# A change to a kernel

A Trainium2 kernel in raw Bass. Each change is traced through the code before it is run; then its result is given, and at the end why.

## The inputs

From the reference program:

~~~python
D_MODEL = 1024
BATCH = 1
SEQ = 512
DEPTH = 1
DEC_BATCH = 8
DEC_SEQ = 1
PAST_LEN = 4096
PAGE_SIZE = 128
D_POOL = D_MODEL // 2
D_RNN = D_MODEL - D_POOL
POOL_WINDOWS = (2, 4, 8, 16)
N_POOL_GROUPS = len(POOL_WINDOWS)
POOL_GROUP = D_POOL // N_POOL_GROUPS
POOL_BUF = max(POOL_WINDOWS) - 1
RNN_HEADS = 8
RNN_HEAD_DIM = D_RNN // RNN_HEADS
CONV_WIDTH = 4
LRU_C = 8.0
D_IN = D_POOL + 2 * D_RNN
N_MEM = 256
XA_HEADS = 4
XA_HEAD_DIM = D_MODEL // XA_HEADS
N_EXPERTS = 64
TOP_K = 8
N_EXPERT_GROUPS = 8
TOPK_GROUPS = 4
D_EXPERT = D_MODEL // 4
D_SHARED = D_EXPERT
ROUTED_SCALE = 2.5
MOE_BLOCK = 128
EPS = 1e-6
kernel_name = 'hybrid_pool_rglru_moe_step'
~~~

The reference program's inputs, by name, type and shape:

~~~text
x_prompt: float32 [1, 512, 1024]
x_sample: float32 [8, 1, 1024]
state_pool: float32 [1, 8, 15, 512]
state_conv: float32 [1, 8, 3, 512]
state_h: float32 [1, 8, 512]
cache_mem_k: float32 [1, 8, 256, 4, 256]
cache_mem_v: float32 [1, 8, 256, 4, 256]
mem_prompt: float32 [1, 256, 1024]
norm_mix: float32 [1, 1024]
w_in: float32 [1, 1024, 1536]
pool_w: float32 [1, 4, 128, 128]
pool_scale: float32 [1, 512]
conv_w: float32 [1, 4, 512]
conv_b: float32 [1, 512]
gate_a_w: float32 [1, 8, 64, 64]
gate_a_b: float32 [1, 512]
gate_x_w: float32 [1, 8, 64, 64]
gate_x_b: float32 [1, 512]
lru_lambda: float32 [1, 512]
norm_pool_out: float32 [1, 512]
norm_rnn_out: float32 [1, 512]
w_out: float32 [1, 1024, 1024]
norm_xattn: float32 [1, 1024]
norm_mem: float32 [1, 1024]
xa_wq: float32 [1, 1024, 1024]
xa_wk: float32 [1, 1024, 1024]
xa_wv: float32 [1, 1024, 1024]
xa_wo: float32 [1, 1024, 1024]
norm_ffn: float32 [1, 1024]
router_w: float32 [1, 1024, 64]
router_bias: float32 [1, 64]
exp_w_gate: float32 [1, 64, 1024, 256]
exp_w_up: float32 [1, 64, 1024, 256]
exp_w_down: float32 [1, 64, 256, 1024]
sh_w_gate: float32 [1, 1024, 256]
sh_w_up: float32 [1, 1024, 256]
sh_w_down: float32 [1, 256, 1024]
norm_final: float32 [1024]
~~~

## The kernel

This version passes the check below. Parts that the changes do not touch are left out, as marked.

~~~python
from contextlib import ExitStack
import concourse.bass as bass
from concourse import mybir
F32, I32, U32, BF16 = mybir.dt.float32, mybir.dt.int32, mybir.dt.uint32, mybir.dt.bfloat16
F32R = mybir.dt.float32r
ACT, ALU, AX = mybir.ActivationFunctionType, mybir.AluOpType, mybir.AxisListType
P = 128
D = 1024
KD = D // P
SEQ, DEC = 512, 8
NT = SEQ + DEC
HALF = NT // 2
# ... lines 13 to 15 left out
DP = D // 2
KP = DP // P
WINDOWS = (2, 4, 8, 16)
PBUF, CBUF = 15, 3
NMEM, MT = 256, 2
HEADS, HD = 4, 256
# ... lines 22 to 28 left out
HALF_K = KD // 2
SPLIT_RING = 3
# ... lines 31 to 40 left out
class Count:
    def __init__(self):
        self.n = {}
    def add(self, ins, sem, k=1):
        ins.then_inc(sem, k)
        self.n[id(sem)] = self.n.get(id(sem), 0) + k
        return sem, self.n[id(sem)]
class Products:
    def __init__(self, order, made, taken):
        self.names = [o[0] for o in order]
        self.no = {n: j for j, n in enumerate(self.names)}
        self.by = [o[1] for o in order]
        self.made, self.taken = made, taken
        self.at = [self.by[:j + 1].count(e) for j, e in enumerate(self.by)]
        self.began, self.sent = 0, dict.fromkeys(taken, 0)
        self.place, self.before, last, nxt = [], [], {}, 0
# ... lines 57 to 64 left out
    def begin(self, pe, name):
        j = self.no[name]
        assert j == self.began, (name, self.names[self.began])
        self.began += 1
        for e in self.taken:
            earlier = [i for i in self.before[j] if self.by[i] == e]
            if earlier:
                pe.wait_ge(self.taken[e], self.at[max(earlier)])
        return self.place[j]
    def made_by(self, ins):
        ins.then_inc(self.made, 1)
    def wait_made(self, eng, name):
        j = self.no[name]
        eng.wait_ge(self.made, j + 1)
        return self.place[j]
    def take(self, ins, name):
        j = self.no[name]
        e = self.by[j]
        self.sent[e] += 1
        assert self.sent[e] == self.at[j], name
        ins.then_inc(self.taken[e], 1)
        return self.taken[e], self.at[j]
    def wait_taken(self, eng, name):
        j = self.no[name]
        eng.wait_ge(self.taken[self.by[j]], self.at[j])
class SplitWeights:
    def __init__(self, J, names, weights, arrived, parts, hi_made, lo_made, half_used):
        self.J, self.names, self.weights, self.arrived, self.parts = J, names, weights, arrived, parts
        self.hi_made, self.lo_made, self.half_used = hi_made, lo_made, half_used
        self.units = 2 * len(names)
    def cut_hi(self, a, u):
        if u >= self.units:
            return
        if u in self.arrived:
            a.wait_ge(self.arrived[u], 16)
        old = u - SPLIT_RING
        if old >= 0 and old % 2:
            a.wait_ge(self.J.made, self.J.no[self.names[old // 2]] + 1)
        elif old >= 0:
            a.wait_ge(self.half_used, old // 2 + 1)
        a.copy(self.parts[:, u % SPLIT_RING, 0], self.weights(u // 2, u % 2)).then_inc(self.hi_made, 1)
    def cut_lo(self, v, u):
        if u >= self.units:
            return
        v.wait_ge(self.hi_made, u + 1)
        v.tensor_tensor(self.parts[:, u % SPLIT_RING, 1], self.weights(u // 2, u % 2),
                        self.parts[:, u % SPLIT_RING, 0].bitcast(F32), ALU.subtract).then_inc(self.lo_made, 1)
    def product(self, pe, pair, n, acts_hi, acts_lo, ready=None):
        p = self.J.begin(pe, self.names[n])
        for u in (2 * n, 2 * n + 1):
            pe.wait_ge(self.lo_made, u + 1)
            for j in range(HALF_K):
                k = (u % 2) * HALF_K + j
                if ready:
                    ready(k)
                hi, lo = self.parts[:, u % SPLIT_RING, 0, j, :], self.parts[:, u % SPLIT_RING, 1, j, :]
                for h in range(2):
                    cols = slice(h * HALF, (h + 1) * HALF)
                    for i, (w, x) in enumerate(((hi, acts_hi), (lo, acts_hi), (hi, acts_lo))):
                        ins = pe.matmul(pair[p][:, h, 0:HALF], w, x[:, k, cols], start=k == 0 and i == 0,
                                        stop=k == KD - 1 and i == 2)
            if u % 2 == 0:
                ins.then_inc(self.half_used, 1)
        self.J.made_by(ins)
def product_order():
    o = [(("xT", t), "dve") for t in range(NTT)] + [("par", "dve"), ("nb1", "dve"), ("sta", "dve")]
    o += [(("z", m), "act") for m in (4, 5, 6, 7, 8, 9, 10, 11)]
    for i in range(KP):
# ... lines 133 to 140 stand in the diff
        if n < len(STEPS):
            o.append((("s", *STEPS[n]), "act", 1))
        if n >= BEHIND:
# ... lines 144 to 147 left out
    o += [(("o", HEADS - 1, 0), "act", 1), ("sS", "act", 1), (("o", HEADS - 1, 1), "act", 1)]
    o += [("pS", "act", 1), ("oS", "act"), ("oST", "act", 1)]
    o += [(("x2", m), "dve") for m in range(KD)] + [("nb3", "dve")]
# ... lines 151 to 158 left out
def trunk(nc, x_prompt, x_sample, state_pool, state_conv, state_h, cache_mem_k, cache_mem_v, mem_prompt, norm_mix,
          w_in, pool_w, pool_scale, conv_w, conv_b, gate_a_w, gate_a_b, gate_x_w, gate_x_b, lru_lambda,
          norm_pool_out, norm_rnn_out, w_out, norm_xattn, norm_mem, xa_wq, xa_wk, xa_wv, xa_wo, norm_ffn, router_w,
# ... lines 162 to 164 left out
    with ExitStack() as ctx:
        def sb(name, shape, dt=F32):
            return ctx.enter_context(nc.sbuf_tensor(name, shape, dt))
        def sem(name):
            return ctx.enter_context(nc.semaphore(name))
        xT = sb("xT", [P, KD, NT])
# ... lines 171 to 179 stand in the diff
        with nc.sbuf_tensor("h1_lo", [P, KD, NT], F32R) as h1_lo, nc.sbuf_tensor("win_parts", [P, SPLIT_RING, 2, HALF_K, P], F32R) as win_parts:
# ... lines 181 to 186 stand in the diff
        regL = sb("regL", [P, 14640])
        par = sb("par", [P, NROWS])
        ident = sb("ident", [P, P])
        ones = sb("ones", [P, P])
        small = sb("small", [P, 160])
        def view(reg, at, *shape):
            n = 1
            for s in shape:
                n *= s
            v = reg[:, at:at + n]
            if len(shape) == 2:
                v = v.rearrange("p (a b) -> p a b", a=shape[0])
            elif len(shape) == 3:
                v = v.rearrange("p (a b c) -> p a b c", a=shape[0], b=shape[1])
            return v
# ... lines 202 to 212 left out
        w_in_v = [view(regA, KD * DP * j, KD, DP) for j in range(3)]
        xraw = view(regL, 6312, NTT, D)
        xsq = view(regL, 11432, D)
        htmp1, ytmp, htmp2 = view(regL, 11432, 2, NT), view(regL, 12552, 2, NT), view(regL, 8320, 2, NT)
        rawP, rawC, rawH = view(regL, 4232, DP), view(regL, 4232 + DP, DP), view(regL, 4232 + 2 * DP, DP)
        rawR = view(regL, 4232 + 3 * DP, P)
        uP = view(regL, 0, KP, PBUF + NT)
        uR = view(regL, 2140, KP, CBUF + NT)
        aT = view(regL, 2140, KP, NT)
        gT = view(regL, 4232, KP, NT)
        cT = view(regL, 6312, KP, NT)
        rT = view(regL, 8392, KP, NT)
        iT = view(regL, 10472, KP, NT)
        sqT = view(regL, 8392, KD, NT)
        stP = view(regL, 12552, KP, DEC, PBUF)
        stC = view(regL, 13032, KP, DEC, CBUF)
        stH = view(regL, 13128, KP, DEC)
        bdw = view(regL, 13160, 2, KP, P)
        hflat = hT[:, :, :].rearrange("p k n -> p (k n)")
        dT = hT[:, 0:KP, :]
        ptmp = [hflat[:, 2080 + 535 * j:2080 + 535 * (j + 1)] for j in range(2)]
        a2 = hflat[:, 3150:3670]
# ... lines 235 to 241 stand in the diff
        mT = view(regA, 2048, KD, NMEM)
        msq = view(regA, 2048, MT, D)
        Kt, Vt = view(regA, 4096, MT, D), view(regA, 6144, MT, D)
        qT = view(regL, 0, KD, NT)
        PT = view(regL, 4160, 2, MT, SEQ)
        kc = [view(regL, 6208 + 2048 * j, MT, D) for j in range(2)]
        kroom = [view(regB, 2048 * j, MT, D) for j in range(4)]
        kcache = kroom + kc + kroom[0:2]
        vspare = [view(regL, 10304, MT, D), view(regL, 12352, MT, D)]
        qb = view(regA, 8192, 2, D)
        pr = view(regA, 10240, 4, NMEM)
# ... lines 253 to 261 stand in the diff
        rw = view(regC, 6144, KD, NE)
        sco = view(regC, 6656, NTT, NE)
        bia = view(regC, 6976, NTT, NE)
        rbias = view(regC, 7296, NE)
        msk = view(regC, 7360, NTT, NE)
        gwt = view(regC, 7680, NTT, NE)
        rows = view(regL, 0, NTT, D)
        sA = view(regL, 5120, KF, NT)
# ... lines 270 to 305 left out
        yX = [view(regL, 0 + D * j, D) for j in range(RING)]
        WG = [view(regA, 0, 2, KD * FE), view(regA, 6144, 2, KD * FE), view(regB, 0, 2, KD * FE)]
        WD = [view(regA, 4096, KF, D), view(regA, 10240, KF, D), view(regB, 4096, KF, D)]
        yf = view(regA, 0, NTT, D)
        gfin = view(regC, 0, D)
        junk = view(regC, 1024, D)
        pair = [ctx.enter_context(nc.psum_tensor(f"pair{j}", [P, 2, 512], F32)) for j in range(3)]
        bank = [pair[j // 2][:, j % 2, :] for j in range(6)]
        pS = ctx.enter_context(nc.psum_tensor("pS", [P, 2, 512], F32))
        made, act_took, dve_took = sem("made"), sem("act_took"), sem("dve_took")
        J = Products(product_order(), made, {"act": act_took, "dve": dve_took})
        x_in, rows_in, states_in, mem_in = [sem(f"x_in{t}") for t in range(NTT)], sem("rows_in"), sem("states_in"), sem("mem_in")
        win_in = [sem(f"win_in{j}") for j in range(4)]
# ... lines 319 to 324 stand in the diff
        consts, bd_zero = sem("consts"), sem("bd_zero")
        dve_step, act_step, pool_step = sem("dve_step"), sem("act_step"), sem("pool_step")
        squares, ss_done, root, inverse, normed = sem("squares"), sem("ss_done"), sem("root"), sem("inverse"), sem("normed")
        mem_scaled, mem_ss, mem_inv = sem("mem_scaled"), sem("mem_ss"), sem("mem_inv")
        conv_done, lru_a, lru_s, lru_m2, lru_m, y_rnn, padded = (
            sem(s) for s in ("conv_done", "lru_a", "lru_s", "lru_m2", "lru_m", "y_rnn", "padded"))
        sp_ready, pooled, d_ready = sem("sp_ready"), sem("pooled"), sem("d_ready")
        stored = sem("stored")
        q_stored, qb_in, qb_used = sem("q_stored"), [sem("qb_in0"), sem("qb_in1")], sem("qb_used")
        kc_in, kb_in, v_in = [sem(f"kc_in{b}") for b in range(4, DEC)], sem("kb_in"), [sem(f"v_in{j}") for j in range(3)]
        kv_stored = sem("kv_stored")
        att_max, att_inv, att_norm = sem("att_max"), sem("att_inv"), sem("att_norm")
        s_max, s_exp, s_norm, s_score = sem("s_max"), sem("s_exp"), sem("s_norm"), sem("s_score")
        silu_done, gated, routed = sem("silu_done"), sem("gated"), sem("routed")
        h_stored, acc_ready, sums_landed, rows_left, clear = sem("h_stored"), sem("acc_ready"), sem("sums_landed"), sem("rows_left"), sem("clear")
        masked, row_table = sem("masked"), sem("row_table")
        wg_in, wd_in = [sem(f"wg_in{j}") for j in range(RING)], [sem(f"wd_in{j}") for j in range(RING)]
        onehot, counted, slots_made, summed, idx_ready = (sem(s) for s in ("onehot", "counted", "slots_made", "summed", "idx_ready"))
        sp_in, sp_exp, tab_ready = sem("sp_in"), sem("sp_exp"), sem("tab_ready")
        gath_in = [sem(f"gath_in{j}") for j in range(RING)]
        turned, turned_a, turned_d, gu_made, silu_b, act_b = (sem(s) for s in ("turned", "turned_a", "turned_d", "gu_made", "silu_b", "act_b"))
        at_made, at_taken, down_made, down_a, down_d, sidx_ready = (
            sem(s) for s in ("at_made", "at_taken", "down_made", "down_a", "down_d", "sidx_ready"))
        sco_ones = sem("sco_ones")
        fin_in = [sem(f"fin_in{t}") for t in range(NTT)]
        fin_ss, fin_root, fin_inv, fin_y, fin_g, sq_added = (sem(s) for s in ("fin_ss", "fin_root", "fin_inv", "fin_y", "fin_g", "sq_added"))
        z_order = [4, 5, 6, 7, 8, 9, 10, 11, 0, 1, 2, 3]
        wout_v, wq_v = view(regB, 0, KD, D), view(regC, 0, KD, D)
        Z = SplitWeights(J, [("z", m) for m in z_order],
                         lambda n, u: w_in_v[n // 4][:, u * HALF_K:(u + 1) * HALF_K, n % 4 * P:(n % 4 + 1) * P],
# ... lines 355 to 364 stand in the diff
            return eng.value_load(NI[0:1, 0:1].bitcast(I32), min_val=1, max_val=40)
        @block.sync
        def _(sp):
# ... lines 368 to 380 left out
            for j, c in enumerate((1, 2, 0)):
                if j == 0:
                    sp.dma_start(w_in_v[j][:, 0:4, :], win[:, 0:4, c * DP:(c + 1) * DP]).then_inc(win_in[3], 16)
                    sp.dma_start(w_in_v[j][:, 4:8, :], win[:, 4:8, c * DP:(c + 1) * DP]).then_inc(win_in[j], 16)
                else:
                    sp.dma_start(w_in_v[j], win[:, :, c * DP:(c + 1) * DP]).then_inc(win_in[j], 16)
# ... lines 387 to 393 left out
            sp.dma_start(wk_v, xa_wk.rearrange("o (k p) n -> p (o k) n", p=P)).then_inc(wk_in, 16)
            sp.dma_start(new_pool_s[0, :, 0:PBUF - 1, :], state_pool[0, :, 1:PBUF, :]).then_inc(stored, 16)
            sp.dma_start(new_conv_s[0, :, 0:CBUF - 1, :], state_conv[0, :, 1:CBUF, :]).then_inc(stored, 16)
            sp.wait_ge(made, J.no[("z", 7)] + 1)
            sp.dma_start(mraw, mem_prompt.rearrange("o (t p) d -> p (o t) d", p=P)).then_inc(mem_in, 16)
# ... lines 399 to 418 stand in the diff
            sp.wait_ge(made, J.no[("x1", KD - 1)] + 1)
            for b in range(4):
                sp.dma_start(kcache[b], ck[:, b]).then_inc(kb_in, 16)
            sp.wait_ge(kv_stored, 32)
# ... lines 423 to 430 left out
            sp.wait_ge(stored, 16 * 8)
            for b in range(DEC):
                if b >= 2:
                    sp.wait_ge(qb_used, b - 1)
# ... lines 435 to 442 left out
            sp.wait_ge(qb_used, DEC)
            sp.dma_start(view(regB, 0, KD, D), xa_wo.rearrange("o (k p) n -> p (o k) n", p=P)).then_inc(wo_in, 16)
            sp.wait_ge(made, J.no["oS"] + 1)
# ... lines 446 to 454 left out
            sp.wait_ge(made, J.no[("su", KF - 1)] + 1)
# ... lines 456 to 476 left out
            for t, (t0, n) in enumerate(TILES):
                sp.wait_ge(fin_y, t + 1)
                dst = y_prompt[0, t0:t0 + n, :] if t < TT else y_sample.rearrange("b o d -> b (o d)")
                sp.dma_start(dst, yf[0:n, t, :]).then_inc(stored, 16)
            sp.wait_ge(stored, 16 * 13)
        @block.gpsimd
        def _(pool):
# ... lines 484 to 498 left out
            for g, w in enumerate(WINDOWS):
                J.wait_taken(pool, ("z", g))
                if g == 0:
                    pool.wait_ge(made, J.no[("z", 3)] + 1)
                src, have, n = uP[:, g, 0:PBUF + SEQ], 1, 0
                while have < w:
                    last = 2 * have == w
                    lo = PBUF if last else 2 * have - 1
                    out = dT[:, g, 0:SEQ] if last else ptmp[n % 2][:, lo:PBUF + SEQ]
                    ins = pool.tensor_tensor(out, src[:, lo:PBUF + SEQ], src[:, lo - have:PBUF + SEQ - have], ALU.add)
                    if last:
                        ins.then_inc(pooled, 1)
                        pool.wait_ge(pooled, g + 1)
# ... lines 512 to 517 stand in the diff
            pool.affine_select(out=valid[:, TT:TT + 1], in_=valid[:, TT:TT + 1], compare_op=ALU.is_gt, fill=0.0,
                               base=DEC, pattern=[[0, 1]], channel_multiplier=-1).then_inc(consts, 1)
            pool.affine_select(out=low, in_=low, compare_op=ALU.is_gt, fill=0.0, base=0, pattern=[[1, P]],
                               channel_multiplier=-1).then_inc(consts, 1)
# ... lines 522 to 531 left out
            limit = pool.to_reg(NT - 1)
# ... lines 533 to 565 left out
        def _(a):
            c = Count()
            def rooted(width):
                n = c.n.get(id(root), 0)
                a.wait_ge(ss_done, n)
                a.wait_ge(inverse, n)
                c.add(a.activation(ssq, pS[:, 0, 0:5], ACT.Sqrt, bias=eps_c, scale=1.0 / width), root)
            def squared(out, x):
                c.add(a.activation(out, x, ACT.Square), squares)
# ... lines 575 to 582 left out
            def cut_norm(tmp, before, first=0, tiles=KD):
                for k in range(tiles):
                    a.wait_ge(h_made, before + k + 1)
                    a.copy(h_hi[:, first + k, :], tmp[:, k % 2, :]).then_inc(h_hi_made, 1)
# ... lines 587 to 596 left out
            for i in range(KP):
# ... lines 598 to 601 left out
                if i == 1:
# ... lines 603 to 605 left out
                    a.wait_ge(act_step, NTT + MT)
# ... lines 607 to 610 left out
            for i in range(KP):
                for what, out, bias in (("r", rT, "gate_a_b"), ("i", iT, "gate_x_b")):
                    p = J.wait_made(a, (what, i))
# ... lines 614 to 617 left out
            for q in range(2):
                p = J.wait_made(a, ("mT", q))
                for j in range(4):
                    k = 4 * q + j
                    cl = COL["norm_mem"] + k
                    ins = a.activation(mT[:, k, :], pair[p][:, j // 2, (j % 2) * NMEM:(j % 2 + 1) * NMEM], ACT.Copy,
                                       scale=par[:, cl:cl + 1])
                J.take(ins, ("mT", q))
            for g in range(KP):
                Z.cut_hi(a, 2 * (2 * KP + g) + 3)
                Z.cut_hi(a, 2 * (2 * KP + g) + 4)
                p = J.wait_made(a, ("z", g))
                J.take(a.copy(halves(uP[:, g, PBUF:PBUF + NT]), pair[p][:, :, 0:HALF]), ("z", g))
            p = J.wait_made(a, "st")
            a.copy(stO[0:CBUF + DEC, 0, :], pair[p][0:CBUF + DEC, 0, :])
            J.take(a.copy(stO[0:PBUF + DEC, 1, :], pair[p][0:PBUF + DEC, 1, :]), "st")
            a.wait_ge(conv_done, KP)
            a.wait_ge(sp_ready, 2)
            J.wait_taken(a, ("i", KP - 1))
            for i in range(KP):
# ... lines 638 to 654 stand in the diff
                J.take(a.activation(halves(dT[:, g, :]), pair[p][:, :, 0:HALF], ACT.Copy, scale=par[:, cl:cl + 1]), ("yp", g))
# ... lines 656 to 671 stand in the diff
            for m in range(KD):
                O.cut_hi(a, 2 * m + 3)
                O.cut_hi(a, 2 * m + 4)
# ... lines 675 to 681 stand in the diff
            Q.cut_hi(a, 2)
            for m in range(KD):
                Q.cut_hi(a, 2 * m + 3)
                Q.cut_hi(a, 2 * m + 4)
                p = J.wait_made(a, ("q", m))
                J.take(a.copy(halves(qT[:, m, :]), pair[p][:, :, 0:HALF]), ("q", m))
# ... lines 688 to 693 stand in the diff
            for n in range(len(STEPS) + BEHIND):
                if n < len(STEPS):
                    q = J.wait_made(a, ("s", *STEPS[n]))
                    r = n % 4
                    a.wait_ge(att_max, n + 1)
                    if n >= 4:
                        a.wait_ge(made, J.no[("pT", *STEPS[n - 4])] + 1)
                    J.take(a.activation(pr[:, r, :], bank[q][:, 0:NMEM], ACT.Exp, bias=nmax[:, r:r + 1],
# ... lines 702 to 706 left out
                if n >= BEHIND:
# ... lines 708 to 711 left out
                    J.take(a.copy(PT[:, h % 2, :, t * P:(t + 1) * P],
                                  bank[q][:, 0:NMEM].rearrange("p (m n) -> p m n", m=MT)), ("pT", h, t))
                    if h and t < 2:
                        out(h - 1, t)
            out(HEADS - 1, 0)
            q = J.wait_made(a, "sS")
            a.wait_ge(s_max, 1)
            J.take(a.activation(pSm[0:nb, :], bank[q][0:nb, 0:NMEM], ACT.Exp, bias=snm[0:nb, :], scale=SCALE,
                                accum_out=sss[0:nb, :]), "sS")
# ... lines 721 to 731 stand in the diff
            p = J.wait_made(a, "rt")
            a.wait_ge(sco_ones, 1)
            a.activation(sco[:, 0:TT, :], pair[p][:, 0, 0:TT * NE].rearrange("p (t e) -> p t e", t=TT), ACT.Sigmoid)
            J.take(a.activation(sco[0:DEC, TT, :], pair[p][0:DEC, 0, TT * NE:NTT * NE], ACT.Sigmoid), "rt")
            for t, (t0, n) in enumerate(TILES):
                p = J.wait_made(a, ("hR", t))
                J.take(a.copy(rows[0:n, t, :].rearrange("p (h n) -> p h n", h=2), pair[p][0:n, :, :]), ("hR", t))
            for m in range(KF):
                p = J.wait_made(a, ("sg", m))
                J.take(a.activation(halves(sA[:, m, :]), pair[p][:, :, 0:HALF], ACT.Silu), ("sg", m))
            a.wait_ge(h_stored, 16 * NTT)
            for t, (t0, n) in enumerate(TILES):
                p = J.wait_made(a, ("xR", t))
                J.take(a.copy(rows[0:n, t, :].rearrange("p (h n) -> p h n", h=2), pair[p][0:n, :, :]), ("xR", t))
# ... lines 746 to 753 left out
            def turn(b):
                a.wait_ge(turned, b + (1 + RING))
                a.copy(hX[:, 0:4, :].rearrange("p k n -> p (k n)"), pair[1][:, 0, 0:4 * SLOTS]).then_inc(turned_a, 1)
            def at(b):
                a.wait_ge(at_made, b + 1)
                a.copy(aX.rearrange("p k n -> p (k n)"), pair[0][:, 1, 0:KF * SLOTS]).then_inc(at_taken, 1)
# ... lines 760 to 775 left out
            for t, (t0, n) in enumerate(TILES):
# ... lines 777 to 779 left out
                a.activation(fin[0:n, 5 + t:6 + t], fin[0:n, t:t + 1], ACT.Sqrt, bias=eps_c[0:n, :], scale=1.0 / D).then_inc(fin_root, 1)
        @block.vector
        def _(v):
# ... lines 783 to 801 left out
            def apply_split(nb, src, tmp, lo, gain, before, first=0, tiles=KD):
                p = J.wait_made(v, nb)
                def leave(k):
                    v.wait_ge(h_hi_made, before + k + 1)
                    v.tensor_tensor(lo[:, first + k, :], tmp[:, k % 2, :], h_hi[:, first + k, :].bitcast(F32),
                                    ALU.subtract).then_inc(h_lo_made, 1)
                for k in range(tiles):
                    if k >= 2:
                        v.wait_ge(h_lo_made, before + k - 1)
# ... lines 811 to 816 left out
                v.wait_ge(h_made, before + tiles)
                J.take(v.tensor_copy(small[:, 100:101], small[:, 101:102]), nb)
            for t, (t0, n) in enumerate(TILES):
                p = J.wait_made(v, ("xT", t))
# ... lines 821 to 890 left out
            for i in range(KP):
# ... lines 892 to 894 left out
                v.wait_ge(*c.add(v.scalar_tensor_tensor(rT[:, i, :], a2, 1.0, rT[:, i, :], ALU.add, ALU.mult), lru_m2))
            v.wait_ge(lru_m, KP)
# ... lines 897 to 903 left out
            t2 = mark(v.tensor_tensor(stH, aT[:, :, SEQ:NT], stH, ALU.mult))
            t3 = [mark(v.tensor_tensor_scan(cT[:, i, 0:SEQ], aT[:, i, 0:SEQ], iT[:, i, 0:SEQ], 0.0, ALU.mult, ALU.add))
                  for i in range(KP)]
            v.wait_ge(*t2)
            step(v.tensor_tensor(cT[:, :, SEQ:NT], stH, iT[:, :, SEQ:NT], ALU.add))
# ... lines 909 to 911 left out
            O.cut_lo(v, 0)
            O.cut_lo(v, 1)
            apply_split("nbp", dT, ytmp, y_lo, "norm_pool_out", KD, 0, KP)
            inverted()
            O.cut_lo(v, 2)
            v.wait_ge(h_lo_made, KD + KP)
# ... lines 918 to 926 stand in the diff
                        c.add(v.tensor_tensor(sqT[:, 0, :], sqT[:, 0, :], sqT[:, m - 1, :], ALU.add), sq_added)
                    p = J.wait_made(v, (what, m))
                    J.take(v.tensor_tensor(halves(xT[:, m, :]), halves(xT[:, m, :]), pair[p][:, :, 0:HALF], ALU.add), (what, m))
            residual("x1", 2 * KP)
            inverted()
            Q.cut_lo(v, 0)
            Q.cut_lo(v, 1)
            apply_split("nb2", xT, htmp2, h2_lo, "norm_xattn", 2 * KD)
            Q.cut_lo(v, 2)
            for u in range(3, Q.units):
                Q.cut_lo(v, u)
            units = [(b, mt) for b in range(DEC) for mt in range(MT)]
            def scores(b, mt):
# ... lines 940 to 949 left out
                if mt == MT - 1:
                    ins.then_inc(qb_used, 1)
            v.wait_ge(stored, 16 * 8)
            v.memset(pad8, 0.0)
            for n in range(len(STEPS) + 1):
                if n < len(STEPS):
# ... lines 956 to 959 left out
                    step(v.tensor_reduce(amax[:, r:r + 1], bank[q][:, 0:NMEM], AX.X, ALU.max))
# ... lines 961 to 968 left out
            nb = DEC * HEADS
            q = J.wait_made(v, "sS")
            step(v.tensor_reduce(smx[0:nb, :], bank[q][0:nb, 0:NMEM], AX.X, ALU.max))
            c.add(v.tensor_scalar(snm[0:nb, :], smx[0:nb, :], -SCALE, None, ALU.mult), s_max)
# ... lines 973 to 980 stand in the diff
            def onehot_(b):
                e = v.value_load(ET[0:1, bass.ds(b, 1)].bitcast(I32), min_val=0, max_val=NE - 1)
                v.tensor_tensor(oneh, iots.unsqueeze(1).to_broadcast((P, NTT, SLOTS)),
# ... lines 984 to 988 left out
            def slots(r, b):
                v.wait_ge(slots_made, b + 1)
                v.tensor_reduce(sums[0:SLOTS, r, :], pS[0:SLOTS, 0, 0:6].rearrange("p (s c) -> p s c", s=2), AX.X,
# ... lines 992 to 1098 left out
            def down(r, b):
                v.wait_ge(down_made, b + (1 + RING))
                v.wait_ge(sidx_ready, b + 1)
                v.tensor_scalar(yX[r][0:SLOTS, 512:D], pair[2][0:SLOTS, 1, :], swl[0:SLOTS, r:r + 1], None, ALU.mult).then_inc(down_d, 1)
# ... lines 1103 to 1125 left out
        def _(pe):
            seen = {"squares": 0, "norms": 1}
            def project(name, weights, acts, ks, ready=None):
                p = J.begin(pe, name)
                for k in ks:
                    if ready:
                        ready(k)
                    for h in range(2):
                        ins = pe.matmul(pair[p][:, h, 0:HALF], weights(k), acts(k)[:, h * HALF:(h + 1) * HALF],
                                        start=k == ks[0], stop=k == ks[-1])
                J.made_by(ins)
            def sum_squares(k, sq, first, last, ready=None):
                if not ready:
                    seen["squares"] += 1
                if first:
                    pe.wait_ge(root, seen["norms"])
                    seen["norms"] += 1
                    pe.matmul(pS[:, 0, 0:NTT], ones[:, :], zero5, start=True, stop=False, skip_group_check=True)
                pe.wait_ge(*(ready or (squares, seen["squares"])))
                for t, (t0, n) in enumerate(TILES):
                    ins = pe.matmul(pS[0:n, 0, t:t + 1], sq[:, k, t0:t0 + n], ones[:, 0:1], start=False,
                                    stop=last and t == NTT - 1, skip_group_check=True)
                if last:
                    ins.then_inc(ss_done, 1)
            def spread(name):
                p = J.begin(pe, name)
                pe.wait_ge(inverse, seen["norms"])
# ... lines 1153 to 1188 left out
            for n in range(2 * KP):
                Z.product(pe, pair, n, h_hi, h1_lo, (lambda k: pe.wait_ge(h_lo_made, k + 1)) if n == 0 else None)
            pe.wait_ge(bd_in, 16 * 4)
            for i in range(KP):
                pe.wait_ge(conv_done, i + 1)
                for s, what in enumerate("ri"):
                    project((what, i), lambda k: bdw[:, s, i, :], lambda k: cT[:, i, :], range(1))
            pe.wait_ge(mem_scaled, MT)
            for q in range(2):
                p = J.begin(pe, ("mT", q))
                for j in range(4):
                    for t in range(MT):
# ... lines 1201 to 1203 left out
                J.made_by(ins)
            for n in range(2 * KP, 3 * KP):
                Z.product(pe, pair, n, h_hi, h1_lo)
            p = J.begin(pe, "st")
            J.wait_taken(pe, ("z", 3))
            for i in range(KP):
# ... lines 1210 to 1245 stand in the diff
                ins = pe.transpose(pair[p][0:1 + DEC, 0, i * P:(i + 1) * P], cT[:, i, SEQ - 1:NT], ident[:, :])
            J.made_by(ins)
            def into_residual(what, product):
                for m in range(KD):
                    product(m)
                added = KD - 2 if what == "x1" else 2 * (KD - 2)
                sum_squares(0, sqT, True, False, (sq_added, added))
                seen["squares"] += KD - 1
                sum_squares(KD - 1, sqT, False, True)
            into_residual("x1", lambda m: O.product(pe, pair, m, h_hi, y_lo,
                                                    (lambda k: pe.wait_ge(h_lo_made, KD + k + 1)) if m == 0 else None))
            spread("nb2")
            for n in range(KD):
                Q.product(pe, pair, n, h_hi, h2_lo, (lambda k: pe.wait_ge(h_lo_made, 2 * KD + k + 1)) if n == 0 else None)
            p = J.begin(pe, "qs")
            for k in range(KD):
                J.wait_taken(pe, ("q", k))
                ins = pe.transpose(pair[p][0:DEC, k // 4, (k % 4) * P:(k % 4 + 1) * P], qT[:, k, SEQ:NT], ident[:, :])
            J.made_by(ins)
            nb = DEC * HEADS
            def out(h, cc):
                q = J.begin(pe, ("o", h, cc))
                J.wait_taken(pe, ("pT", h, TT - 1))
                for m in range(MT):
                    lo = h * HD + cc * P
                    ins = pe.matmul(bank[q], Vt[:, m, lo:lo + P], PT[:, h % 2, m, :], start=m == 0, stop=m == MT - 1)
# ... lines 1272 to 1291 left out
            pe.wait_ge(qb_used, DEC)
# ... lines 1293 to 1301 left out
            p = J.begin(pe, "oS")
# ... lines 1303 to 1306 left out
            for h in range(HEADS):
                for b in range(DEC):
                    for m in range(MT):
                        ins = pe.matmul(pair[p][0:DEC, h // 2, h % 2 * HD:(h % 2 + 1) * HD],
                                        pad8[:, m * HEADS + h, b * DEC:(b + 1) * DEC], vc[b][:, m, h * HD:(h + 1) * HD],
                                        start=b == 0 and m == 0, stop=b == DEC - 1 and m == MT - 1)
            J.made_by(ins)
            q = J.begin(pe, "oST")
            J.wait_taken(pe, "oS")
# ... lines 1316 to 1325 stand in the diff
            pe.wait_ge(rw_in, 32)
            for t, (t0, n) in enumerate(TILES):
                for k in range(KD):
                    ready(k)
                    ins = pe.matmul(pair[p][0:n, 0, t * NE:(t + 1) * NE], hT[:, k, t0:t0 + n], rw[:, k, :], start=k == 0, stop=k == KD - 1)
            J.made_by(ins)
            def rows_of(name, src, t0, n):
                p = J.begin(pe, name)
                for k in range(KD):
                    ins = pe.transpose(pair[p][0:n, k // 4, (k % 4) * P:(k % 4 + 1) * P], src[:, k, t0:t0 + n], ident[:, :])
                J.made_by(ins)
            for t, (t0, n) in enumerate(TILES):
                rows_of(("hR", t), hT, t0, n)
# ... lines 1339 to 1456 left out
~~~

## The check

Each version is built for the chip and then run in the instruction-level simulator with its race detector on. The run must end, and the outputs must be finite and agree with the reference within bounds. A version can fail by a data race, a semaphore race, a deadlock, NaN or inf, wrong values, a read of memory that it has not written, or a refusal by the build. The simulator fills memory that was never written with NaN and refuses most reads of bytes that still belong to an earlier tile.

## Change 1, to the kernel above

~~~diff
--- before.py
+++ after.py
@@ -133,8 +133,8 @@
         o += [(("r", i), "act"), (("i", i), "act")]
     o += [(("mT", q), "act") for q in range(2)]
     o += [(("z", m), "act") for m in range(4)] + [("st", "act")]
-    o += [(("K", t), "act") for t in range(MT)] + [(("V", t), "act") for t in range(MT)] + [(("KT", q), "act") for q in range(2)]
-    o += [(("yp", g), "act") for g in range(KP)] + [("nbp", "dve"), ("nbr", "dve"), ("hl", "act")]
+    o += [(("K", t), "act") for t in range(MT)] + [(("yp", g), "act") for g in range(KP)] + [(("V", 0), "act"), (("KT", 0), "act")]
+    o += [("nbp", "dve"), (("KT", 1), "act"), (("V", 1), "act"), ("nbr", "dve"), ("hl", "act")]
     o += [(("x1", m), "dve") for m in range(KD)] + [("nb2", "dve")]
     o += [(("q", m), "act") for m in range(KD)] + [("qs", "act")]
     for n in range(len(STEPS) + BEHIND):
@@ -171,9 +171,7 @@
         with nc.sbuf_tensor("h_hi", [P, KD, NT], F32R) as h_hi:
             pass
         hT = sb("hT", [P, KD, NT])
-        with nc.sbuf_tensor("unused_A1", [P, 2048], F32), nc.sbuf_tensor("wout_parts", [P, SPLIT_RING, 2, HALF_K, P], F32R) as wout_parts:
-            pass
-        with nc.sbuf_tensor("unused_A", [P, 8192], F32), nc.sbuf_tensor("wq_parts", [P, SPLIT_RING, 2, HALF_K, P], F32R) as wq_parts:
+        with nc.sbuf_tensor("unused_A", [P, 8192], F32), nc.sbuf_tensor("w_parts", [P, SPLIT_RING, 2, HALF_K, P], F32R) as w_parts:
             pass
         regA = sb("regA", [P, 12288])
         regB = sb("regB", [P, 8192])
@@ -181,6 +179,8 @@
             pass
         regC = sb("regC", [P, 8192])
         with nc.sbuf_tensor("y_lo", [P, KD, NT], F32R) as y_lo:
+            pass
+        with nc.sbuf_tensor("unused_L2", [P, 6144], F32), nc.sbuf_tensor("o_hi", [P, KD, NT], F32R) as o_hi:
             pass
         with nc.sbuf_tensor("unused_L", [P, 4160], F32), nc.sbuf_tensor("h2_lo", [P, KD, NT], F32R) as h2_lo:
             pass
@@ -235,7 +235,7 @@
         sqP = view(regL, 0, KP, NT)
         stO = view(regA, 8192, 2, DP)
         plw = view(regA, 10240, KP, P)
-        hlO = view(regA, 9216, DP)
+        hlO = view(regA, 11264, DP)
         wk_v, wv_v = view(regB, 0, KD, D), view(regC, 0, KD, D)
         mraw = view(regA, 0, MT, D)
         KT = view(regA, 0, KD, NMEM)
@@ -253,9 +253,9 @@
         sS = view(regA, 11264, MT, DEC * HEADS)
         pSm = view(regA, 11328, NMEM)
         pad8 = view(regA, 11648, MT * HEADS, DEC * DEC)
-        oSr = view(regA, 10240, D)
+        oSr = view(regL, 4160, D)
         qsr = view(regL, 5184, D)
-        oT = hT
+        oT, o_lo = hT, h_hi
         vc = [view(regC, 2048 * j, MT, D) for j in range(4)] + vspare + [view(regA, 2048, MT, D), view(regA, 4096, MT, D)]
         sgw, suw = view(regC, 0, KD, FE), view(regC, 2048, KD, FE)
         sdw = view(regC, 4096, KF, D)
@@ -319,6 +319,8 @@
         h_made, h_hi_made, h_lo_made = sem("h_made"), sem("h_hi_made"), sem("h_lo_made")
         split_z = [sem(s) for s in ("win_hi", "win_lo", "win_half_used")]
         split_o = [sem(s) for s in ("wout_hi", "wout_lo", "wout_half_used")]
+        split_x = [sem(s) for s in ("wo_hi", "wo_lo", "wo_half_used")]
+        o_hi_made, o_lo_made, group_added = sem("o_hi_made"), sem("o_lo_made"), sem("group_added")
         split_q = [sem(s) for s in ("wq_hi", "wq_lo", "wq_half_used")]
         wk_in, wv_in, bd_in, plw_in = sem("wk_in"), sem("wv_in"), sem("bd_in"), sem("plw_in")
         wout_in, wq_in, wo_in, sh_in, rw_in = sem("wout_in"), sem("wq_in"), sem("wo_in"), sem("sh_in"), sem("rw_in")
@@ -355,10 +357,13 @@
                          {0: win_in[3], 1: win_in[0], 8: win_in[1], 16: win_in[2]}, win_parts, *split_z)
         O = SplitWeights(J, [("x1", m) for m in range(KD)],
                          lambda n, u: wout_v[:, u * HALF_K:(u + 1) * HALF_K, n * P:(n + 1) * P],
-                         {0: wout_in}, wout_parts, *split_o)
+                         {0: wout_in}, w_parts, *split_o)
+        X = SplitWeights(J, [("x2", m) for m in range(KD)],
+                         lambda n, u: wout_v[:, u * HALF_K:(u + 1) * HALF_K, n * P:(n + 1) * P],
+                         {0: wo_in}, w_parts, *split_x)
         Q = SplitWeights(J, [("q", m) for m in range(KD)],
                          lambda n, u: wq_v[:, u * HALF_K:(u + 1) * HALF_K, n * P:(n + 1) * P],
-                         {0: wq_in}, wq_parts, *split_q)
+                         {0: wq_in}, w_parts, *split_q)
         block = ctx.enter_context(nc.Block())
         halves = lambda v: v.rearrange("p (h n) -> p h n", h=2)
         def turns(eng):
@@ -399,20 +404,19 @@
             sp.wait_ge(made, J.no[("z", 3)] + 1)
             sp.dma_start(wv_v, xa_wv.rearrange("o (k p) n -> p (o k) n", p=P)).then_inc(wv_in, 16)
             sp.dma_start(plw, pool_w.rearrange("o g c d -> c (o g) d")).then_inc(plw_in, 16)
-            sp.wait_ge(made, J.no[("K", 1)] + 1)
-            sp.dma_start(view(regB, 0, KD, D), w_out.rearrange("o (k p) n -> p (o k) n", p=P)).then_inc(wout_in, 16)
-            sp.wait_ge(made, J.no[("V", 1)] + 1)
-            sp.dma_start(view(regC, 0, KD, D), xa_wq.rearrange("o (k p) n -> p (o k) n", p=P)).then_inc(wq_in, 16)
             J.wait_taken(sp, "st")
             sp.dma_start(new_conv_p[0, 0], stO[0:CBUF, 0, :]).then_inc(stored, 16)
             sp.dma_start(new_conv_s[0, :, CBUF - 1, :], stO[CBUF:CBUF + DEC, 0, :]).then_inc(stored, 16)
             sp.dma_start(new_pool_p[0, 0], stO[0:PBUF, 1, :]).then_inc(stored, 16)
             sp.dma_start(new_pool_s[0, :, PBUF - 1, :], stO[PBUF:PBUF + DEC, 1, :]).then_inc(stored, 16)
+            sp.wait_ge(made, J.no[("K", 1)] + 1)
+            sp.dma_start(view(regB, 0, KD, D), w_out.rearrange("o (k p) n -> p (o k) n", p=P)).then_inc(wout_in, 16)
             J.wait_taken(sp, ("V", 1))
             sp.dma_start(new_k.rearrange("o b (t p) h d -> p (o b t) (h d)", p=P), Kt).then_inc(kv_stored, 16)
             sp.dma_start(new_v.rearrange("o b (t p) h d -> p (o b t) (h d)", p=P), Vt).then_inc(kv_stored, 16)
             ck = cache_mem_k.rearrange("o b (t p) h d -> p (o b) t (h d)", p=P)
             cv = cache_mem_v.rearrange("o b (t p) h d -> p (o b) t (h d)", p=P)
+            sp.dma_start(view(regC, 0, KD, D), xa_wq.rearrange("o (k p) n -> p (o k) n", p=P)).then_inc(wq_in, 16)
             J.wait_taken(sp, "hl")
             sp.dma_start(new_h_p[0], hlO[0:1, :]).then_inc(stored, 16)
             sp.dma_start(new_h_s[0], hlO[1:1 + DEC, :]).then_inc(stored, 16)
@@ -512,6 +516,12 @@
                     else:
                         step(ins)
                     src, have, n = ptmp[n % 2], 2 * have, n + 1
+            for sq, before in ((sqP, 0), (rT, KP)):
+                for k in range(1, KP):
+                    pool.wait_ge(squares, before + k + 1)
+                    if k > 1:
+                        pool.wait_ge(group_added, (KP - 1) * (before // KP) + k - 1)
+                    pool.tensor_tensor(sq[:, 0, :], sq[:, 0, :], sq[:, k, :], ALU.add).then_inc(group_added, 1)
             pool.wait_ge(ss_done, 4)
             step(pool.memset(valid, 1.0))
             step(pool.memset(low, 1.0))
@@ -638,17 +648,17 @@
                 c.add(a.activation(aT[:, i, :], rT[:, i, :], ACT.Exp, scale=nsp[:, i:i + 1]), lru_a)
             for i in range(KP):
                 c.add(a.activation(rT[:, i, :], rT[:, i, :], ACT.Tanh, scale=psp[:, i:i + 1]), lru_s)
-            for what, out in (("K", Kt), ("V", Vt)):
-                for t in range(MT):
-                    if what == "K" and t == 1:
-                        for i in range(KP):
-                            a.wait_ge(lru_m2, i + 1)
-                            c.add(a.activation(rT[:, i, :], rT[:, i, :], ACT.Sqrt), lru_m)
-                    p = J.wait_made(a, (what, t))
-                    J.take(a.copy(out[:, t, :].rearrange("p (h n) -> p h n", h=2), pair[p][:, :, :]), (what, t))
-            for q in range(2):
+            def take_kv(what, out, t):
+                p = J.wait_made(a, (what, t))
+                J.take(a.copy(out[:, t, :].rearrange("p (h n) -> p h n", h=2), pair[p][:, :, :]), (what, t))
+            def take_kt(q):
                 p = J.wait_made(a, ("KT", q))
                 J.take(a.copy(KT[:, 4 * q:4 * q + 4, :].rearrange("p (h k) n -> p h (k n)", h=2), pair[p][:, :, :]), ("KT", q))
+            take_kv("K", Kt, 0)
+            for i in range(KP):
+                a.wait_ge(lru_m2, i + 1)
+                c.add(a.activation(rT[:, i, :], rT[:, i, :], ACT.Sqrt), lru_m)
+            take_kv("K", Kt, 1)
             for g in range(KP):
                 p = J.wait_made(a, ("yp", g))
                 cl = COL["pool_scale"] + g
@@ -656,16 +666,20 @@
             for g in range(KP):
                 J.wait_taken(a, ("yp", g))
                 squared(sqP[:, g, :], dT[:, g, :])
-            rooted(DP)
             for i in range(KP):
                 a.wait_ge(y_rnn, i + 1)
                 squared(rT[:, i, :], gT[:, i, :])
-            a.wait_ge(kv_stored, 32)
+            take_kv("V", Vt, 0)
+            rooted(DP)
+            take_kt(0)
+            a.wait_ge(stored, 16 * 6)
             O.cut_hi(a, 0)
             O.cut_hi(a, 1)
             cut_norm(ytmp, KD, 0, KP)
             rooted(DP)
+            take_kt(1)
             O.cut_hi(a, 2)
+            take_kv("V", Vt, 1)
             cut_norm(ytmp, KD + KP, KP, KP)
             p = J.wait_made(a, "hl")
             J.take(a.copy(hlO[0:1 + DEC, :], pair[p][0:1 + DEC, 0, :]), "hl")
@@ -675,7 +689,6 @@
                 J.wait_taken(a, ("x1", m))
                 squared(sqT[:, m, :], xT[:, m, :])
             rooted(D)
-            a.wait_ge(stored, 16 * 8)
             for u in range(2):
                 Q.cut_hi(a, u)
             cut_norm(htmp2, 2 * KD)
@@ -688,6 +701,7 @@
             p = J.wait_made(a, "qs")
             J.take(a.copy(qsr[0:DEC, :].rearrange("p (h n) -> p h n", h=2), pair[p][0:DEC, :, :]), "qs")
             nb = DEC * HEADS
+            a.wait_ge(stored, 16 * 8)
             def out(h, cc):
                 q = J.wait_made(a, ("o", h, cc))
                 J.take(a.copy(oT[:, 2 * h + cc, 0:SEQ], bank[q]), ("o", h, cc))
@@ -721,11 +735,21 @@
             out(HEADS - 1, 1)
             q = J.wait_made(a, "pS")
             J.take(a.copy(pad8[:, :, 0:DEC * DEC:DEC + 1], bank[q][:, 0:MT * nb].rearrange("p (g b) -> p g b", b=DEC)), "pS")
+            a.wait_ge(qb_used, DEC)
+            J.wait_taken(a, ("o", HEADS - 1, 1))
+            for k in range(KD):
+                a.copy(o_hi[:, k, 0:SEQ], oT[:, k, 0:SEQ]).then_inc(o_hi_made, 1)
+            for u in range(3):
+                X.cut_hi(a, u)
             p = J.wait_made(a, "oS")
             J.take(a.copy(oSr[0:DEC, :].rearrange("p (h n) -> p h n", h=2), pair[p][0:DEC, :, :]), "oS")
             q = J.wait_made(a, "oST")
             J.take(a.copy(oT[:, :, SEQ:NT], bank[q][:, 0:KD * DEC].rearrange("p (k b) -> p k b", k=KD)), "oST")
+            J.wait_taken(a, "oST")
+            a.copy(o_hi[:, :, SEQ:NT], oT[:, :, SEQ:NT]).then_inc(o_hi_made, 1)
             for m in range(KD):
+                X.cut_hi(a, 2 * m + 3)
+                X.cut_hi(a, 2 * m + 4)
                 J.wait_taken(a, ("x2", m))
                 squared(sqT[:, m, :], xT[:, m, :])
             rooted(D)
@@ -918,9 +942,9 @@
             apply_split("nbr", gT, ytmp, y_lo, "norm_rnn_out", KD + KP, KP, KP)
             def residual(what, before):
                 for m in range(KD):
-                    if what == "x1":
-                        O.cut_lo(v, 2 * m + 3)
-                        O.cut_lo(v, 2 * m + 4)
+                    W = O if what == "x1" else X
+                    W.cut_lo(v, 2 * m + 3)
+                    W.cut_lo(v, 2 * m + 4)
                     if 2 <= m < KD:
                         v.wait_ge(squares, before + m)
                         v.wait_ge(sq_added, c.n.get(id(sq_added), 0)) if m > 2 else None
@@ -973,8 +997,15 @@
             J.wait_taken(v, "sS")
             step(v.reciprocal(srs[0:nb, :], sss[0:nb, :]))
             c.add(v.tensor_scalar(pSm[0:nb, :], pSm[0:nb, :], srs[0:nb, :], None, ALU.mult), s_norm)
+            for k in range(KD):
+                v.wait_ge(o_hi_made, k + 1)
+                v.tensor_tensor(o_lo[:, k, 0:SEQ], oT[:, k, 0:SEQ], o_hi[:, k, 0:SEQ].bitcast(F32), ALU.subtract).then_inc(o_lo_made, 1)
+            for u in range(3):
+                X.cut_lo(v, u)
             v.wait_ge(made, J.no["oS"] + 1)
             c.add(v.memset(sco, 1.0), sco_ones)
+            v.wait_ge(o_hi_made, KD + 1)
+            v.tensor_tensor(o_lo[:, :, SEQ:NT], oT[:, :, SEQ:NT], o_hi[:, :, SEQ:NT].bitcast(F32), ALU.subtract).then_inc(o_lo_made, 1)
             residual("x2", 2 * KP + KD)
             inverted()
             apply("nb3", xT, hT, "norm_ffn", KD)
@@ -1210,36 +1241,40 @@
                 pe.transpose(pair[p][0:CBUF + DEC, 0, i * P:(i + 1) * P], uR[:, i, SEQ:CBUF + NT], ident[:, :])
                 ins = pe.transpose(pair[p][0:PBUF + DEC, 1, i * P:(i + 1) * P], uP[:, i, SEQ:PBUF + NT], ident[:, :])
             J.made_by(ins)
-            for what, w, arrived in (("K", wk_v, wk_in), ("V", wv_v, wv_in)):
-                pe.wait_ge(arrived, 16)
-                for t in range(MT):
-                    p = J.begin(pe, (what, t))
-                    for k in range(KD):
-                        if what == "K" and t == 0:
-                            J.wait_taken(pe, ("mT", k // 4))
-                        for h in range(2):
-                            ins = pe.matmul(pair[p][:, h, :], mT[:, k, t * P:(t + 1) * P], w[:, k, h * 512:(h + 1) * 512],
-                                            start=k == 0, stop=k == KD - 1)
-                    J.made_by(ins)
-            for q in range(2):
+            def kv(what, w, t):
+                p = J.begin(pe, (what, t))
+                for k in range(KD):
+                    if what == "K" and t == 0:
+                        J.wait_taken(pe, ("mT", k // 4))
+                    for h in range(2):
+                        ins = pe.matmul(pair[p][:, h, :], mT[:, k, t * P:(t + 1) * P], w[:, k, h * 512:(h + 1) * 512],
+                                        start=k == 0, stop=k == KD - 1)
+                J.made_by(ins)
+            def turn_keys(q):
                 p = J.begin(pe, ("KT", q))
-                if q == 0:
-                    J.wait_taken(pe, ("K", 1))
+                J.wait_taken(pe, ("K", 1))
                 for j in range(4):
                     for t in range(MT):
                         k = 4 * q + j
                         ins = pe.transpose(pair[p][:, j // 2, (j % 2) * NMEM + t * P:(j % 2) * NMEM + (t + 1) * P],
                                            Kt[:, t, k * P:(k + 1) * P], ident[:, :])
                 J.made_by(ins)
+            pe.wait_ge(wk_in, 16)
+            for t in range(MT):
+                kv("K", wk_v, t)
             pe.wait_ge(plw_in, 16)
             for g in range(KP):
                 pe.wait_ge(d_ready, g + 1)
                 project(("yp", g), lambda k: plw[:, g, :], lambda k: dT[:, g, :], range(1))
-            for k in range(KP):
-                sum_squares(k, sqP, k == 0, k == KP - 1)
+            pe.wait_ge(wv_in, 16)
+            kv("V", wv_v, 0)
+            sum_squares(0, sqP, True, True, (group_added, KP - 1))
+            turn_keys(0)
             spread("nbp")
-            for k in range(KP):
-                sum_squares(k, rT, k == 0, k == KP - 1)
+            sum_squares(0, rT, True, True, (group_added, 2 * (KP - 1)))
+            seen["squares"] += 2 * KP
+            turn_keys(1)
+            kv("V", wv_v, 1)
             spread("nbr")
             p = J.begin(pe, "hl")
             for i in range(KP):
@@ -1316,10 +1351,8 @@
             for k in range(KD):
                 ins = pe.transpose(bank[q][:, k * DEC:(k + 1) * DEC], oSr[0:DEC, k * P:(k + 1) * P], ident[0:DEC, 0:DEC])
             J.made_by(ins)
-            wo_v = view(regB, 0, KD, D)
-            J.wait_taken(pe, "oST")
-            pe.wait_ge(wo_in, 16)
-            into_residual("x2", lambda m: project(("x2", m), lambda k: wo_v[:, k, m * P:(m + 1) * P], lambda k: oT[:, k, :], range(KD)))
+            pe.wait_ge(o_lo_made, KD + 1)
+            into_residual("x2", lambda m: X.product(pe, pair, m, o_hi, o_lo))
             spread("nb3")
             ready = normed_tiles(0, "nb3", KD)
             p = J.begin(pe, "rt")
~~~

### Trace

1. Hunks in order.
- Order list: K0, K1, yp0-3, V0, KT0, nbp, KT1, V1, nbr, hl replaces K, V, KT, yp, nbp, nbr, hl.
- `wout_parts` and `wq_parts` become one `w_parts` behind 8192 columns, so regA 8192..11264 (3*2*4*128 = 3072).
- New `o_hi` [P, 8, 520] F32R behind 6144 columns at the place where `regL` is then allocated.
- `hlO` moves to regA 11264..11776, `oSr` to regL 4160..5184, and `o_lo = h_hi` shares bytes with `oT = hT`.
- New semaphores: `split_x`, `o_hi_made`, `o_lo_made`, `group_added`. New ring user X for x2.
- Sync: w_out and wq loads are issued later.
- Pool: adds the squares of sqP and rT.
- Scalar: K/V/KT takes reordered, stored/kv_stored waits changed, `o_hi` copies and X cuts added.
- Vector: X cuts in `residual`, plus `o_lo` subtractions.
- PE: reordered products, single-tile sums of squares, and x2 through `X.product`.

2. Does PE issue products in the listed order? PE runs kv K0, K1, yp0-3, V0, a sum, KT0, nbp, a sum, KT1, V1, nbr, hl. This equals the list. Scalar takes K0, K1, yp0-3, V0, KT0, KT1, V1, hl, which matches the "act" entries, and vector takes nbp, nbr. The asserts in `begin` and `take` hold.

3. Can the new order block? The lines that choose `place` are left out. Scalar takes V0 after the rT squares, which need `y_rnn`. Its sqrt work for `lru_m` sits before K1, and nothing printed makes it depend on V0. The second `rooted(DP)` needs the second sum, which PE issues after nbp and before KT1. Scalar has done `cut_norm` by then. KT1 and V1 need only earlier scalar takes. No cycle appears in the printed lines.

4. Pool counts. sqP, before=0: k=1 waits squares 2; k=2 waits 3 and group_added 1; k=3 waits 4 and 2. rT, before=4: k=1 waits 6; k=2 waits 7 and group_added 3+1=4; k=3 waits 8 and 5. PE waits 3, then 6. `seen["squares"] += 2 * KP` gives 8, then x1 adds 7 and 1 and waits for 16, the same total as `residual("x1", 2 * KP)` expects. Both pool operands are in SBUF, which is legal. y_lo overwrites sqP only after nbp is made, and that follows group_added 3.

5. Does `w_parts` overwrite live bytes for O? Slots are 8192, 9216 and 10240. stO (8192..9216) needs its four stores. Two state stores and four stO stores make 6, and `a.wait_ge(stored, 16 * 6)` stands before `O.cut_hi(a, 0)`. The two hl stores come only after hl is taken, later on scalar, so no other increment can meet that wait. plw (10240..10752) was last read by yp, whose results scalar has taken. mT (2048..4096) and Kt (4096..6144) lie outside the ring, so removing the kv_stored wait there exposes nothing; sync still has `sp.wait_ge(kv_stored, 32)`.

6. Sync waits. The stO stores precede `made` for K1 and the V1 wait, so scalar's wait for 6 is reachable. w_out enters regB after K1, the last reader of wk_v. wq enters regC after V1 is taken. Both close.

7. Q shares the ring with O. `Q.cut_hi(a, 0)` follows `J.wait_taken(a, ("x1", m))` up to m=7, so every O product is complete. hlO at 11264 starts exactly at the ring's end, hence the moved wait for 8 is harmless: sS, pSm and pad8 overlap hlO, but vector and scalar both wait for 8 first.

8. X's ring over qb (8192..10240) and pr (10240..11264). `a.wait_ge(qb_used, DEC)` closes qb. o(3,1) taken implies that the last pT transposes are done, which closes pr. Unit 3 waits for half_used 1, unit 4 for x2,0 made; these are X's own counts. wo_in is waited for at unit 0.

9. `o_lo` over `oT`: `v.tensor_tensor(o_lo[:, k, 0:SEQ], oT[:, k, 0:SEQ], ...)` is elementwise in place, after scalar has read oT[k] (o_hi_made k+1). The sample columns are disjoint and wait for KD+1 = 9. oSr at 4160..5184 covers PT slot 0, whose last reader (head 2) precedes oS on PE. These hold.

10. Where does `o_hi` lie, and who else uses those columns? The y_lo block closes before `regL` is allocated, so y_lo is regL 0..4160, and h2_lo behind 4160 columns is 4160..8320, ending where htmp2 (8320) begins. By the same placement o_hi is regL 6144..10304, ending where vspare (10304) begins. At its write the earlier tenants are qsr/PT's end (6144..6208) and kc (6208..10304). Both are finished by qb_used 8 and o(3,1) taken.

11. And the tenants while it is being read? `sqT = view(regL, 8392, KD, NT)` covers 8392..12552. The overlap with o_hi is 8392..10304. o_hi tile k is at 6144+520k: tile 4 is 8224..8744, tile 5 is 8744..9264, tile 7 ends at 10304.

12. Run the x2 loop. m=0: scalar issues cuts 3 and 4 (the latter waits for x2,0 made), waits for x2,0 taken, then `squared(sqT[:, m, :], xT[:, m, :])` writes 8392..8912, inside tiles 4 and 5. PE meanwhile runs x2,1, whose `X.product` reads `acts_hi` = o_hi for k = 0..7, and x2,2 to x2,7 read all eight again. No wait puts scalar's square behind those readers: it knows only x2,0. m=1 writes 8912..9432, tiles 5 and 6; m=3 writes 9952..10472, reaching the end of tile 7. Vector also sums into sqT[:, 0]. Before the change x2 read oT in hT, so this overlap is new. For x1, y_lo (0..4160) is clear of sqT.

13. Could a later wait save it? PE needs unit 3's lo cut for k=4..7 of x2,1, and unit 3 is cut before scalar's square. PE can therefore be reading tile 4 while scalar writes it. If scalar runs first, PE reads squares as activations. The engines have independent streams, ordered only by semaphores.

14. Ranking: the unordered scalar write of sqT[0] against PE's reads of o_hi tiles 4 and 5 exists on every schedule. Wrong x2 sums follow from it, but the access conflict is met first. The forecast is a data race in the x2 phase.

Verdict before the run: it fails with a data race (chance of passing: 4 in 100).

### Result

The version failed with a data race.

~~~text
RaceCondition: Single-core race (core 0)
WRITE(regL) without proper synchronization with prior op READ(o_hi) which is PE instruction #1813, but this WRITE is only synchronized with PE instructions through #1788.
Prior Instruction I-4552 :  PE Matmult wait:S[wo_lo]>=4 out=[dt.float32@pair2_set:[[1024, 128], [1, 260]]] in=[dt.float32r@o_hi_set+2080:[[4160, 128], [1, 260]], dt.float32r@w_parts_set:[[3072, 128], [1, 128]]] start_tensor_calc=False stop_tensor_calc=False tile_size=(128, 128) tile_position=(0, 0) 
Current Instruction I-1006 : ACT Activation wait:S[dve_took]>=20 out=[dt.float32@regL_set+8392:[[14640, 128], [1, 520]]] in=[dt.float32@xT_set:[[4160, 128], [1, 520]], 0, 1, 0] func=ActivationFunctionType.Square  update:S[squares]++1
~~~

## Trying a fix

Step 12 found it: `WRITE(regL)` at +8392 is `sqT[:, 0]`; `READ(o_hi)` at `o_hi_set+2080` covers regL 8224..8484, in tile 4. `o_hi` needs 4160 columns clear of `sqT`, `oSr` and `vspare`; regL 0..4160, dead `qT`, supplies them without another wait.

~~~diff
--- before.py
+++ after.py
@@ -181,5 +181,5 @@
         with nc.sbuf_tensor("y_lo", [P, KD, NT], F32R) as y_lo:
             pass
-        with nc.sbuf_tensor("unused_L2", [P, 6144], F32), nc.sbuf_tensor("o_hi", [P, KD, NT], F32R) as o_hi:
+        with nc.sbuf_tensor("o_hi", [P, KD, NT], F32R) as o_hi:
             pass
         with nc.sbuf_tensor("unused_L", [P, 4160], F32), nc.sbuf_tensor("h2_lo", [P, KD, NT], F32R) as h2_lo:
~~~

`o_hi` becomes regL 0..4160, below `oSr` at 4160 and `sqT` at 8392. Its writer has already waited for `("o", HEADS - 1, 1)`, behind every reader of `qT`; `rows` is written only after `("hR", t)` is made, behind x2. No count or space total changes. The risk is a left-out use of these columns in the x2 phase, or a hidden later fault; neither seems likely, so a pass is expected. Chance of passing: 87 in 100.

The patched version passed the check.

The run bears out the cause: with `o_hi` at regL 0..4160 the version passes, though it was not run on a chip. The patch cures the fault, since `sqT` and `o_hi` no longer share bytes. It adds no wait and gives up no part of the change. The forecast's doubt about left-out uses of these columns is settled for the simulator only.

## Why change 1 failed

When two engines use the same bytes and at least one of them writes, a semaphore must order them; the Trainium skill's architecture page calls unsynchronised access to the same memory a real hazard, so the values could be wrong on a chip too. Moreover `X.cut_hi(a, 2 * m + 3)` makes unit 5 only after the m=0 square on the same scalar queue, so x2,2 reads squares in tile 4 on any schedule (not run).

Before the change the same square was safe because x2 read `oT` in `hT`; for x1, `y_lo` ends at 4160.

The trace in hindsight. The forecast was right. Steps 11 to 13 decided it, and they hold: the square is ordered only behind x2,0, while later products still read the tile. Steps 4, 5, 7 and 8 recount correctly: 3 and 6 group additions, six stores before the ring is cut, and unit 3 behind `half_used` 1. Step 3 rests on the left-out `place` lines and step 10 on inferred placement. The message's offsets fit that placement, and the patched version, which keeps the new order, settles step 3's deadlock doubt in the simulator.

To carry over. When a change gives a product's operand a new home over an existing region, list every scratch buffer written while that product loop still runs, and check that its columns are disjoint or that its writer waits for the last product that reads the bytes it overwrites, not just the first.
